# Two-layer modulated transformer encoder with three attention groups and gated feed-forward

A Trainium2 kernel in Tile, and a series of changes to it. Each change is traced through the code, then its result is given.

For each of two layers the kernel projects the activations, runs three attention groups, applies the output projection and a LayerNorm, then a gated feed-forward and a second LayerNorm. `wload` streams each weight block by `sy.dma_start` into a `raw` tile and splits it into `hi` and `lo` on the Scalar and Vector (or GpSimd) engines, and the Tensor engine accumulates both parts into PSUM banks tagged `g`, `s`, `pt` or `y`. `ada` streams the modulation weights through the same `raw` slots, reduces them on the Vector engine into `mods`, and is paced by `credit` and completed by `need`. Most activations live in two tagged sets of SBUF slots, 24 of `t1k` and 28 of `t2k`. Semaphores derived from the reads and writes of each tile order the engines, and `issue_after` adds a few issue-order edges.

## The inputs

The reference program's inputs, by name, type and shape:

~~~text
x: float32 [1, 256, 2048]
c: float32 [1, 2048]
w_ada: float32 [2, 2048, 12288]
b_ada: float32 [2, 12288]
w_in: float32 [2, 2048, 3648]
na_rpb: float32 [2, 4, 15, 31]
mla_q_norm: float32 [2, 512]
mla_kv_norm: float32 [2, 256]
mla_w_uq: float32 [2, 512, 1152]
mla_w_ukv: float32 [2, 256, 1536]
swa_sink: float32 [2, 6]
out_norm_g: float32 [2, 2048]
w_o: float32 [2, 2048, 2048]
ln1_g: float32 [2, 2048]
ln1_b: float32 [2, 2048]
w_gu: float32 [2, 2048, 11264]
w_down: float32 [2, 5632, 2048]
ln2_g: float32 [2, 2048]
ln2_b: float32 [2, 2048]
~~~

## The kernel

This version passes the check below.

~~~python
import math
from contextlib import ExitStack
import numpy as np
import concourse.bass as bass
import concourse.tile as tile
from concourse import mybir
from concourse._compat import with_exitstack
F32 = mybir.dt.float32
F32R = mybir.dt.float32r
AF = mybir.ActivationFunctionType
ALU = mybir.AluOpType
AX = mybir.AxisListType
PSUM = bass.MemoryType.PSUM
P = 128
D = 2048
S = 256
L = 2
KT = D // P
GRID_W = 64
WIN_COLS = 16
A_HEADS = 4
B_HEADS = 6
C_HEADS = 6
C_KV = 2
ROPE = 64
D_FF = 5632
NFF = D_FF // P
FFG = 4
GSZ = NFF // FFG
ALPHA = (2 * L) ** 0.25
LN_EPS = 1e-5
RMS_EPS = 1e-6
BIG = 1e30
SC_AC = 128 ** -0.5
SC_B = 192 ** -0.5
NVEC = 96 + 64 + 4 + 2 + 16
T2K, T1K = 28, 24
DEFER = 3
RATE = ((0.19, 0.15, 0.1), (0.12, 0.08, 0.08))
V_ADA, V_LN1G, V_LN1B, V_LN2G, V_LN2B = 0, 96, 112, 128, 144
V_QN, V_KVN, V_GN = 160, 164, 166
C_ID, C_FOLD, C_CS, C_MASK, C_ONES, C_DIST = 0, 128, 256, 512, 576, 704
NCONST = 1088
SLOPES = [float(np.float32(2.0 ** (-8.0 * (i + 1) / C_HEADS))) for i in range(C_HEADS)]
@with_exitstack
def tile_encoder(ctx: ExitStack, tc: tile.TileContext, xT, cB, w_ada, vecs, rpb, sink, consts,
                 w_in, w_va, w_vc, w_uq, w_ukv, w_o, w_gu, w_dn, out):
    nc = tc.nc
    pe, ve, ac, po, sy = nc.tensor, nc.vector, nc.scalar, nc.gpsimd, nc.sync
    cst = ctx.enter_context(tc.tile_pool(name="cst", bufs=1))
    wp = ctx.enter_context(tc.tile_pool(name="wp", bufs=1))
    sb = ctx.enter_context(tc.tile_pool(name="sb", bufs=1))
    ps = ctx.enter_context(tc.tile_pool(name="ps", bufs=1, space=PSUM))
    def t2k(name):
        return sb.tile([P, 512], F32, tag="t2k", bufs=T2K, name=name)
    def t2kr(name):
        return sb.tile([P, 512], F32R, tag="t2k", bufs=T2K, name=name)
    def t1k(name):
        return sb.tile([P, S], F32, tag="t1k", bufs=T1K, name=name)
    def tmp(name, tag="tmp", bufs=6):
        return sb.tile([P, S], F32, tag=tag, bufs=bufs, name=name)
    def small(name, n=2):
        return sb.tile([P, n], F32, tag="small", bufs=24, name=name)
    def pg(name):
        return ps.tile([P, 512], F32, tag="g", bufs=4, name=name)
    def pa(tag, bufs, name):
        return ps.tile([P, 512], F32, tag=tag, bufs=bufs, name=name)
    cs = cst.tile([P, NCONST], F32, name="cs")
    ident = cs[:, C_ID:C_ID + P]
    fold = cs[:, C_FOLD:C_FOLD + P]
    cossin = cs[:, C_CS:C_CS + S]
    maskc = cs[:, C_MASK:C_MASK + GRID_W]
    ones = cs[:, C_ONES:C_ONES + P]
    dist = cs[:, C_DIST:C_DIST + 384]
    cond = cst.tile([P, D], F32, name="cond")
    sy.dma_start(out=cond, in_=cB)
    vec = cst.tile([P, L * NVEC], F32, name="vec")
    sy.dma_start(out=vec, in_=vecs)
    sy.dma_start(out=cs, in_=consts)
    snk = cst.tile([P, L * C_HEADS], F32, name="snk")
    sy.dma_start(out=snk, in_=sink)
    nsnk = cst.tile([P, L * C_HEADS], F32, name="nsnk")
    ve.tensor_scalar(out=nsnk, in0=snk, scalar1=-1.0, scalar2=None, op0=ALU.mult)
    ac.activation(out=cond, in_=cond, func=AF.Silu)
    xspin = cst.tile([P, 512], F32R, name="xspin")
    ac.activation(out=xspin, in_=cond[:, :512], func=AF.Copy)
    eps_ln = cst.tile([P, 1], F32, name="eps_ln")
    ve.memset(eps_ln, LN_EPS)
    warm = cst.tile([P, 1], F32, name="warm")
    eps_rms = cst.tile([P, 1], F32, name="eps_rms")
    ve.memset(eps_rms, RMS_EPS)
    ax = cst.tile([P, KT, S], F32, name="ax")
    def vcol(l, c, n=1):
        return vec[:, l * NVEC + c:l * NVEC + c + n]
    mods = {}
    for l in range(L):
        for part in range(6):
            mods[l, part] = cst.tile([P, KT], F32, name=f"mod{l}_{part}")
    gate = [None]
    last_mm = [None]
    ada_pending = ([(0, p, k) for k in range(KT) for p in (1, 0)]
                   + [(0, 2, k) for k in range(KT)]
                   + [(0, p, k) for k in range(KT) for p in (4, 3)]
                   + [(0, 5, k) for k in range(KT)]
                   + [(1, p, k) for p in (1, 0, 2, 4, 3, 5) for k in range(KT)])
    def ada_finish(l, part, c0, n):
        m = mods[l, part][:, c0:c0 + n]
        b = vcol(l, V_ADA + part * KT + c0, n)
        plus = 0.0 if part in (0, 3) else 1.0
        ve.scalar_tensor_tensor(out=m, in0=m, scalar=plus, in1=b, op0=ALU.add, op1=ALU.add)
    def ada(n):
        for _ in range(n):
            if not ada_pending:
                return
            l, part, k = ada_pending.pop(0)
            w = wp.tile([P, D], F32, tag="raw", bufs=4, name=f"ada{l}_{part}_{k}")
            sy.dma_start(out=w, in_=w_ada[l, part * KT + k])
            with after(gate[0]), tc.high_priority(-1000):
                ve.tensor_tensor_reduce(out=w, in0=w, in1=cond, op0=ALU.mult, op1=ALU.add, scale=1.0,
                                        scalar=0.0, accum_out=mods[l, part][:, k:k + 1])
            if l == 0 and part in (0, 1, 3, 4):
                ada_finish(l, part, k, 1)
            elif k == KT - 1:
                ada_finish(l, part, 0, KT)
    credit = [0.0, 0.0]
    def need(l, part, k=KT - 1):
        while (l, part, k) in ada_pending:
            ada(1)
    def pace(us):
        credit[0] += credit[1] * us
        while credit[0] >= 1.0:
            credit[0] -= 1.0
            ada(1)
    uid = [0]
    def raw_ins(i):
        return i.ins if hasattr(i, "ins") else i
    def after(*ins):
        st = ExitStack()
        for i in ins:
            if i is not None:
                st.enter_context(tc.issue_after(i))
        return st
    def wload(src, cols, splits, gates=(), lo_eng=None):
        uid[0] += 1
        u = uid[0]
        pace(5.2 * cols / 2048)
        raw = wp.tile([P, 2048], F32, tag="raw", bufs=4, name=f"raw{u}")
        sy.dma_start(out=raw[:, :cols], in_=src)
        res = []
        c0 = 0
        for i, n in enumerate(splits):
            hi = wp.tile([P, 1024], F32R, tag="hi", bufs=4, name=f"hi{u}_{i}")
            lo = wp.tile([P, 1024], F32R, tag="lo", bufs=4, name=f"lo{u}_{i}")
            eng = lo_eng[i] if lo_eng else ve
            with after(*gates):
                ac.activation(out=hi[:, :n], in_=raw[:, c0:c0 + n], func=AF.Copy)
                eng.tensor_tensor(out=lo[:, :n], in0=raw[:, c0:c0 + n], in1=hi[:, :n].bitcast(F32),
                                  op=ALU.subtract)
            res.append((c0, n, hi, lo))
            c0 += n
        def get(c, n):
            for s0, m, hi, lo in res:
                if s0 <= c and c + n <= s0 + m:
                    return hi[:, c - s0:c - s0 + n], lo[:, c - s0:c - s0 + n]
            raise AssertionError
        return get
    def gemm_t(acc, get, c0, X, kts):
        for i, k in enumerate(kts):
            h, lo = get(c0 + i * P, P)
            pe.matmul(acc[:], lhsT=h, rhs=X[k][:], start=(i == 0), stop=False)
            last_mm[0] = raw_ins(pe.matmul(acc[:, :S], lhsT=lo, rhs=X[k][:, :S], start=False,
                                           stop=(i == len(kts) - 1)))
    def gemm_block(accs, src, X, gates=None, lo_eng=None):
        nb = len(accs)
        per = KT // nb
        for p_ in range(nb):
            g_ = gates[min(p_, 1)] if gates else ()
            get = wload(src[p_], 2048, (1024, 1024), g_, lo_eng if p_ else None)
            for j in range(per):
                k = p_ * per + j
                xk = X(k)
                for i, acc in enumerate(accs):
                    h, lo = get((j * nb + i) * P, P)
                    pe.matmul(acc[:], lhsT=h, rhs=xk[:], start=(k == 0), stop=False)
                    pe.matmul(acc[:, :S], lhsT=lo, rhs=xk[:, :S], start=False, stop=(k == KT - 1))
    def combine(acc, dst, scale=1.0):
        t = tmp(f"cmb{uid[0]}")
        if isinstance(scale, float):
            ac.activation(out=t, in_=acc[:, S:], func=AF.Copy, scale=scale)
        else:
            ac.activation(out=t, in_=acc[:, S:], func=AF.Identity, scale=scale)
        ve.scalar_tensor_tensor(out=dst, in0=acc[:, :S], scalar=scale, in1=t, op0=ALU.mult, op1=ALU.add)
    def split(u, dst):
        ac.activation(out=dst[:, :S], in_=u, func=AF.Copy)
        return ve.tensor_tensor(out=dst[:, S:], in0=u, in1=dst[:, :S].bitcast(F32), op=ALU.subtract)
    def token_stat(sums, n, cols, st):
        for j, s_ in enumerate(sums):
            for h in range(2):
                c = cols[j] + h
                last_mm[0] = raw_ins(pe.matmul(st[:, c:c + 1], lhsT=s_[:, h * P:(h + 1) * P], rhs=n, start=True,
                                               stop=True))
    inv = {}
    for nm in (512, 256, 768, 2048):
        inv[nm] = cst.tile([P, 1], F32, name=f"inv{nm}")
        ve.memset(inv[nm], 1.0 / nm)
    def rms_bcast(sumsq, n, name):
        st = pa("y", 1, f"st_{name}")
        token_stat([sumsq], inv[n], [0], st)
        r = small(f"r_{name}")
        ac.activation(out=r, in_=st[:, 0:2], func=AF.Sqrt, bias=eps_rms[:, 0:1], scale=1.0)
        ve.reciprocal(out=r, in_=r)
        dg = tmp(f"dg_{name}", "dg", 2)
        for h in range(2):
            ve.tensor_scalar(out=dg[:, h * P:(h + 1) * P], in0=ident, scalar1=r[:, h:h + 1], scalar2=None,
                             op0=ALU.mult)
        bc = pa("y", 1, f"bc_{name}")
        pe.matmul(bc[:, :S], lhsT=ones, rhs=dg[:], start=True, stop=True)
        return bc
    def acc_sq(acc_tile, src, first, name):
        if first:
            ac.activation(out=acc_tile, in_=src, func=AF.Square)
        else:
            t = tmp(name)
            ac.activation(out=t, in_=src, func=AF.Square)
            po.tensor_tensor(out=acc_tile, in0=acc_tile, in1=t, op=ALU.add)
    def attend(name, score, bias, nsink, sinkcol, V, vcol0, yacc):
        pace(3.0)
        sc = pa("s", 2, f"s_{name}")
        score(sc)
        mn = small(f"mn_{name}")
        rs = small(f"rs_{name}")
        pp = sb.tile([P, 2, S], F32, tag="pp", bufs=2, name=f"pp_{name}")
        dg = tmp(f"dg_{name}", "dg", 2)
        for t in range(2):
            st = sc[:, t * S:(t + 1) * S]
            if bias is None:
                ve.tensor_reduce(out=mn[:, t:t + 1], in_=st, axis=AX.X, op=ALU.min)
                src = st
            else:
                ve.tensor_tensor_reduce(out=pp[:, t], in0=st, in1=bias(t), op0=ALU.add, op1=ALU.min,
                                        scale=1.0, scalar=3.0e38, accum_out=mn[:, t:t + 1])
                src = pp[:, t]
            if nsink is not None:
                ve.tensor_tensor(out=mn[:, t:t + 1], in0=mn[:, t:t + 1], in1=nsink, op=ALU.min)
            ac.activation(out=pp[:, t], in_=src, func=AF.Exp, scale=-1.0, bias=mn[:, t:t + 1],
                          accum_out=rs[:, t:t + 1])
        if nsink is not None:
            es = small(f"es_{name}")
            ac.activation(out=es, in_=mn, func=AF.Exp, scale=1.0, bias=sinkcol)
            ve.tensor_tensor(out=rs, in0=rs, in1=es, op=ALU.add)
        ve.reciprocal(out=rs, in_=rs)
        ve.tensor_scalar(out=dg[:, :P], in0=ident, scalar1=rs[:, 0:1], scalar2=None, op0=ALU.mult)
        ac.activation(out=dg[:, P:], in_=ident, func=AF.Copy, scale=rs[:, 1:2])
        ptp = pa("pt", 1, f"ptp_{name}")
        for b in range(2):
            for t in range(2):
                pe.matmul(ptp[:, b * S + t * P:b * S + (t + 1) * P], lhsT=pp[:, t, b * P:(b + 1) * P],
                          rhs=dg[:, t * P:(t + 1) * P], start=True, stop=True)
        pt = sb.tile([P, 512], F32, tag="pts", bufs=2, name=f"pt_{name}")
        ac.activation(out=pt, in_=ptp, func=AF.Copy)
        for b in range(2):
            pe.matmul(yacc, lhsT=V[b][:, vcol0:vcol0 + P], rhs=pt[:, b * S:(b + 1) * S],
                      start=(b == 0), stop=(b == 1))
    def qk_score(q, k):
        def f(sc):
            for t in range(2):
                pe.matmul(sc[:, t * S:(t + 1) * S], lhsT=q[:, t * P:(t + 1) * P], rhs=k[:], start=True, stop=True)
        return f
    def first_x(k):
        ada(2)
        if k % 4 == 0:
            sy.dma_start(out=ax[:, k:k + 4], in_=xT[:, k:k + 4])
        u = tmp(f"u0_{k}")
        ac.activation(out=u, in_=ax[:, k], func=AF.Identity, scale=mods[0, 1][:, k:k + 1],
                      bias=mods[0, 0][:, k:k + 1])
        xk = t2kr(f"X0_{k}")
        split(u, xk)
        po.tensor_scalar(out=ax[:, k], in0=ax[:, k], scalar1=ALPHA, scalar2=None, op0=ALU.mult)
        return xk
    def rms_scale_split(raws, bc, gcol, name):
        res = []
        for i, r in enumerate(raws):
            ve.scalar_tensor_tensor(out=r, in0=r, scalar=gcol(i), in1=bc[:, :S], op0=ALU.mult, op1=ALU.mult)
            y = t2kr(f"{name}_{i}")
            split(r, y)
            res.append(y)
        return res
    def spin(name, n):
        d_ = pa("s", 2, f"spin{name}")
        with after(last_mm[0]):
            for _ in range(n):
                pe.matmul(d_[:], lhsT=xspin[:, :P], rhs=xspin[:], start=True, stop=True)
    def ln_and_next(l, which, s1, s2, last, q1, a1):
        gb = V_LN1G if which == 1 else V_LN2G
        spin(f"a{l}_{which}", 6)
        st = pa("y", 1, f"lnst{l}_{which}")
        token_stat([s1, s2], inv[2048], [0, 2], st)
        spin(f"b{l}_{which}", 6)
        m = sb.tile([P, 8], F32, tag="lnsm", bufs=2, name=f"lnm{l}_{which}")
        ac.activation(out=m[:, 4:6], in_=st[:, 0:2], func=AF.Square)
        ve.tensor_tensor(out=m[:, 4:6], in0=st[:, 2:4], in1=m[:, 4:6], op=ALU.subtract)
        ac.activation(out=m[:, 6:8], in_=m[:, 4:6], func=AF.Sqrt, bias=eps_ln[:, 0:1], scale=1.0)
        ve.reciprocal(out=m[:, 0:2], in_=m[:, 6:8])
        ve.scalar_tensor_tensor(out=m[:, 2:4], in0=st[:, 0:2], scalar=-1.0, in1=m[:, 0:2],
                                op0=ALU.mult, op1=ALU.mult)
        dg = sb.tile([P, 512], F32, tag="pts", bufs=2, name=f"lndg{l}_{which}")
        bcr = pa("pt", 1, f"lnbr{l}_{which}")
        bcn = pa("y", 1, f"lnbn{l}_{which}")
        for i in range(4):
            d_ = dg[:, i * P:(i + 1) * P]
            if i < 2:
                last_d = raw_ins(ve.tensor_scalar(out=d_, in0=ident, scalar1=m[:, i:i + 1], scalar2=None,
                                                  op0=ALU.mult))
            else:
                last_a = raw_ins(ac.activation(out=d_, in_=ident, func=AF.Copy, scale=m[:, i:i + 1]))
            if i % 2 == 1:
                last_mm[0] = raw_ins(pe.matmul((bcr if i == 1 else bcn)[:, :S], lhsT=ones,
                                               rhs=dg[:, (i - 1) * P:(i + 1) * P], start=True, stop=True))
        spin(f"c{l}_{which}", 7)
        gates = [(q1, a1), ()]
        if last:
            for k in range(KT):
                t = tmp(f"lt{l}_{which}_{k}")
                ve.tensor_tensor(out=t, in0=ax[:, k], in1=bcr[:, :S], op=ALU.mult)
                ve.tensor_tensor(out=t, in0=t, in1=bcn[:, :S], op=ALU.add)
                ac.activation(out=ax[:, k], in_=t, func=AF.Identity, scale=vcol(l, gb + k), bias=vcol(l, gb + KT + k))
                if k % 2 == 1:
                    sy.dma_start(out=out[:, k - 1:k + 1], in_=ax[:, k - 1:k + 1])
            return None, None, None
        sc_, sh_ = (mods[l, 4], mods[l, 3]) if which == 1 else (mods[l + 1, 1], mods[l + 1, 0])
        cf = cst.tile([P, 4, KT], F32, tag="cf", bufs=2, name=f"cf{l}_{which}")
        lg, lb = vcol(l, gb, KT), vcol(l, gb + KT, KT)
        def coef(k0, n):
            a_, b_ = cf[:, 0, k0:k0 + n], cf[:, 1, k0:k0 + n]
            po.tensor_tensor(out=a_, in0=lg[:, k0:k0 + n], in1=sc_[:, k0:k0 + n], op=ALU.mult)
            po.tensor_tensor(out=b_, in0=lb[:, k0:k0 + n], in1=sc_[:, k0:k0 + n], op=ALU.mult)
            po.tensor_tensor(out=b_, in0=b_, in1=sh_[:, k0:k0 + n], op=ALU.add)
        by_k = l == 0 and which == 1
        if not by_k:
            coef(0, KT)
        po.tensor_scalar(out=cf[:, 2], in0=lg, scalar1=ALPHA, scalar2=None, op0=ALU.mult)
        po.tensor_scalar(out=cf[:, 3], in0=lb, scalar1=ALPHA, scalar2=None, op0=ALU.mult)
        Xn = {}
        def make(k):
            if by_k:
                need(l, 4, k)
                need(l, 3, k)
                coef(k, 1)
            t = tmp(f"lt{l}_{which}_{k}")
            ve.tensor_tensor(out=t, in0=ax[:, k], in1=bcr[:, :S], op=ALU.mult)
            ve.tensor_tensor(out=t, in0=t, in1=bcn[:, :S], op=ALU.add)
            u = tmp(f"lu{l}_{which}_{k}")
            xk = t2kr(f"X{l}_{which}_{k}")
            g_, b_ = cf[:, 0, k:k + 1], cf[:, 1, k:k + 1]
            if k < 2:
                ac.activation(out=xk[:, :S], in_=t, func=AF.Identity, scale=g_, bias=b_)
                ve.tensor_scalar(out=u, in0=t, scalar1=g_, scalar2=b_, op0=ALU.mult, op1=ALU.add)
                i_ = ve.tensor_tensor(out=xk[:, S:], in0=u, in1=xk[:, :S].bitcast(F32), op=ALU.subtract)
            else:
                ac.activation(out=u, in_=t, func=AF.Identity, scale=g_, bias=b_)
                i_ = split(u, xk)
            po.tensor_scalar(out=ax[:, k], in0=t, scalar1=cf[:, 2, k:k + 1], scalar2=cf[:, 3, k:k + 1],
                             op0=ALU.mult, op1=ALU.add)
            if k == 1:
                gates[1] = (raw_ins(i_),)
            if k == KT - 1:
                gate[0] = raw_ins(i_)
            Xn[k] = xk
            return xk
        return make, Xn, gates
    def residual(l, acc, n, gate_, s1, s2, final, name):
        if final and n == KT - 1:
            for o in (0, S):
                ve.scalar_tensor_tensor(out=ax[:, n], in0=acc[:, o:o + S], scalar=gate_, in1=ax[:, n],
                                        op0=ALU.mult, op1=ALU.add)
        else:
            t = tmp(f"rt_{name}")
            ac.activation(out=t, in_=acc[:, S:], func=AF.Identity, scale=gate_)
            po.tensor_tensor(out=ax[:, n], in0=ax[:, n], in1=t, op=ALU.add)
            ve.scalar_tensor_tensor(out=ax[:, n], in0=acc[:, :S], scalar=gate_, in1=ax[:, n], op0=ALU.mult, op1=ALU.add)
        if final:
            if n == 0:
                ac.activation(out=s1, in_=ax[:, n], func=AF.Copy)
                ac.activation(out=s2, in_=ax[:, n], func=AF.Square)
            else:
                q = tmp(f"rq_{name}")
                i1 = ac.activation(out=q, in_=ax[:, n], func=AF.Square)
                (ve if n == KT - 1 else po).tensor_tensor(out=s1, in0=s1, in1=ax[:, n], op=ALU.add)
                d1 = ve.tensor_tensor(out=s2, in0=s2, in1=q, op=ALU.add)
                return raw_ins(d1), raw_ins(i1)
        return None
    allk = list(range(KT))
    made, X, gates = first_x, {}, None
    for l in range(L):
        def w_in_tile(n, dst, scale=1.0):
            get = wload(w_in[l, n], 2048, (1024, 1024))
            acc = pg(f"in{l}_{n}")
            gemm_t(acc, get, 0, X, allk)
            combine(acc, dst, scale)
        def v_proj(src, width, npieces, name):
            acc = [pg(f"v{name}{l}_{h}") for h in range(2)]
            per = KT // npieces
            for p_ in range(npieces):
                get = wload(src[l, p_], 2048, (1024, 1024))
                for j in range(per):
                    k = p_ * per + j
                    hi, lo = get(j * width, width)
                    for h in range(2):
                        xh = X[k][:, h * P:(h + 1) * P]
                        xl = X[k][:, S + h * P:S + (h + 1) * P]
                        o = acc[h][:, :width]
                        pe.matmul(o, lhsT=xh, rhs=hi, start=(k == 0), stop=False)
                        pe.matmul(o, lhsT=xh, rhs=lo, start=False, stop=False)
                        pe.matmul(o, lhsT=xl, rhs=hi, start=False, stop=(k == KT - 1))
                V = []
            for h in range(2):
                v = t2k(f"V{name}{l}_{h}")
                ac.activation(out=v[:, :width], in_=acc[h][:, :width], func=AF.Copy)
                V.append(v)
            return V
        qa = [t1k(f"qa{l}_{h}") for h in range(A_HEADS)]
        ka = [t1k(f"ka{l}_{h}") for h in range(A_HEADS)]
        nba = sb.tile([P, A_HEADS, 384], F32, tag="nba", bufs=1, name=f"nba{l}")
        sy.dma_start(out=nba, in_=rpb[l])
        if l == 0:
            accs = [pg(f"in{l}_{i}") for i in range(4)] + [pa("s", 2, f"in{l}_{i}") for i in (4, 5)]
            accs += [pa("pt", 1, f"in{l}_6"), pa("y", 1, f"in{l}_7")]
        else:
            accs = [pa("s", 2, f"in{l}_{i}") for i in (0, 1)] + [pg(f"in{l}_{i}") for i in (2, 3)]
        def x_of(k):
            X[k] = made(k)
            return X[k]
        gemm_block(accs, w_in[l], x_of, gates, None if l == 0 else (ve, po))
        credit[1] = RATE[l][0]
        for i, acc in enumerate(accs):
            combine(acc, qa[i] if i < A_HEADS else ka[i - A_HEADS], -SC_AC if i < A_HEADS else 1.0)
        for i in range(len(accs), 2 * A_HEADS):
            w_in_tile(i, ka[i - A_HEADS])
        for h in range(A_HEADS):
            nv = nba[:, h].rearrange("p (r c) -> p r c", c=GRID_W)
            ve.scalar_tensor_tensor(out=nv, in0=nv, scalar=-1.0,
                                    in1=maskc.unsqueeze(1).to_broadcast([P, 6, GRID_W]),
                                    op0=ALU.mult, op1=ALU.add)
        Va = v_proj(w_va, 512, 4, "a")
        Y = [None] * KT
        def group(name, heads, run_head, gofs, kofs):
            ys = []
            sq = t1k(f"sq{name}{l}")
            for h in range(heads):
                yp = pa("y", 1, f"y{name}{l}_{h}")
                run_head(h, yp[:, :S])
                y = t1k(f"yr{name}{l}_{h}")
                ac.activation(out=y, in_=yp[:, :S], func=AF.Copy)
                acc_sq(sq, y, h == 0, f"ysq{name}{l}_{h}")
                ys.append(y)
            bc = rms_bcast(sq, heads * P, f"{name}{l}")
            for i, y in enumerate(rms_scale_split(ys, bc, lambda i: vcol(l, V_GN + kofs + i), f"Y{name}{l}")):
                Y[kofs + i] = y
        def head_a(h, yacc):
            attend(f"a{l}_{h}", qk_score(qa[h], ka[h]),
                   lambda t: nba[:, h, (2 - 2 * t) * GRID_W:(6 - 2 * t) * GRID_W], None, None, Va, h * P, yacc)
        group("a", A_HEADS, head_a, 0, 0)
        cq = [t1k(f"cq{l}_{i}") for i in range(4)]
        ckv = [t1k(f"ckv{l}_{i}") for i in range(2)]
        kr = t1k(f"kr{l}")
        sqk = t1k(f"sqk{l}")
        sqq = t1k(f"sqq{l}")
        w_in_tile(22, kr)
        ve.tensor_tensor(out=kr, in0=kr, in1=cossin, op=ALU.mult)
        kpp = pa("pt", 1, f"kpp{l}")
        pe.matmul(kpp[:, :S], lhsT=fold, rhs=kr[:], start=True, stop=True)
        kpe = t1k(f"kpe{l}")
        ac.activation(out=kpe, in_=kpp[:, :S], func=AF.Copy)
        for i in range(2):
            w_in_tile(20 + i, ckv[i])
            acc_sq(sqk, ckv[i], i == 0, f"sqkt{l}_{i}")
        bc = rms_bcast(sqk, 256, f"kv{l}")
        Xkv = rms_scale_split(ckv, bc, lambda i: vcol(l, V_KVN + i), f"Xkv{l}")
        for i in range(4):
            w_in_tile(16 + i, cq[i])
            acc_sq(sqq, cq[i], i == 0, f"sqqt{l}_{i}")
        bc = rms_bcast(sqq, 512, f"q{l}")
        Xq = rms_scale_split(cq, bc, lambda i: vcol(l, V_QN + i), f"Xq{l}")
        get = wload(w_ukv[l, :, 0:1536], 1536, (768, 768))
        kn = []
        for h in range(B_HEADS):
            acc = pg(f"kn{l}_{h}")
            gemm_t(acc, get, h * 256, Xkv, [0, 1])
            k_ = t1k(f"kn{l}_{h}")
            combine(acc, k_)
            kn.append(k_)
        get = wload(w_ukv[l, :, 1536:3072], 1536, (768, 768))
        vb = sb.tile([P, 2, 768], F32, tag="nba", bufs=1, name=f"vb{l}")
        Vb = [vb[:, h] for h in range(2)]
        for h in range(2):
            for j in range(2):
                acc = pg(f"vb{l}_{h}_{j}")
                o = acc[:, :384]
                for k in range(2):
                    hi, lo = get(k * 768 + j * 384, 384)
                    xh = Xkv[k][:, h * P:(h + 1) * P]
                    xl = Xkv[k][:, S + h * P:S + (h + 1) * P]
                    pe.matmul(o, lhsT=xh, rhs=hi, start=(k == 0), stop=False)
                    pe.matmul(o, lhsT=xh, rhs=lo, start=False, stop=False)
                    pe.matmul(o, lhsT=xl, rhs=hi, start=False, stop=(k == 1))
                ac.activation(out=Vb[h][:, j * 384:(j + 1) * 384], in_=o, func=AF.Copy)
        qn, qp = [], []
        for g in range(3):
            get = wload(w_uq[l, g], 2048, (1024, 1024))
            for j in range(2):
                h = 2 * g + j
                acc = pg(f"qn{l}_{h}")
                gemm_t(acc, get, (2 * j) * 512, Xq, [0, 1, 2, 3])
                q_ = t1k(f"qn{l}_{h}")
                combine(acc, q_, -SC_B)
                qn.append(q_)
                acc = pg(f"qp{l}_{h}")
                gemm_t(acc, get, (2 * j + 1) * 512, Xq, [0, 1, 2, 3])
                q_ = t1k(f"qp{l}_{h}")
                combine(acc, q_, -SC_B)
                ve.tensor_tensor(out=q_, in0=q_, in1=cossin, op=ALU.mult)
                qp.append(q_)
        def head_b(h, yacc):
            def score(sc):
                for t in range(2):
                    o = sc[:, t * S:(t + 1) * S]
                    pe.matmul(o, lhsT=qn[h][:, t * P:(t + 1) * P], rhs=kn[h][:], start=True, stop=False)
                    pe.matmul(o, lhsT=qp[h][:, t * P:(t + 1) * P], rhs=kpe[:], start=False, stop=True)
            attend(f"b{l}_{h}", score, None, None, None, Vb, h * P, yacc)
        group("b", B_HEADS, head_b, 0, 4)
        qc = [t1k(f"qc{l}_{h}") for h in range(C_HEADS)]
        kc = [t1k(f"kc{l}_{h}") for h in range(C_KV)]
        for h in range(C_KV):
            w_in_tile(14 + h, kc[h])
        for h in range(C_HEADS):
            w_in_tile(8 + h, qc[h], -SC_AC)
        Vc = v_proj(w_vc, 256, 2, "c")
        def head_c(h, yacc):
            nb = sb.tile([P, 384], F32, tag="nbc", bufs=2, name=f"nbc{l}_{h}")
            po.tensor_scalar(out=nb, in0=dist, scalar1=SLOPES[h], scalar2=None, op0=ALU.mult)
            g = h // (C_HEADS // C_KV)
            attend(f"c{l}_{h}", qk_score(qc[h], kc[g]), lambda t: nb[:, (1 - t) * P:(1 - t) * P + S],
                   nsnk[:, l * C_HEADS + h:l * C_HEADS + h + 1], snk[:, l * C_HEADS + h:l * C_HEADS + h + 1],
                   Vc, g * P, yacc)
        group("c", C_HEADS, head_c, 0, 10)
        s1 = sb.tile([P, S], F32, tag="s1", bufs=1, name=f"s1_{l}_1")
        s2 = sb.tile([P, S], F32, tag="s2", bufs=1, name=f"s2_{l}_1")
        korder = list(range(KT))
        need(l, 2)
        for n in range(KT):
            if n == KT - 4:
                need(l, 3, KT - 1 if l else KT - 1 - DEFER)
                credit[1] = 0.0
            get = wload(w_o[l, n], 2048, (1024, 1024))
            acc = pg(f"o{l}_{n}")
            gemm_t(acc, get, 0, [Y[k] for k in korder], allk)
            r_ = residual(l, acc, n, mods[l, 2][:, n:n + 1], s1, s2, True, f"o{l}_{n}")
            if n == KT - 2:
                lastr = r_
        made, X, gates = ln_and_next(l, 1, s1, s2, False, *lastr)
        s1 = sb.tile([P, S], F32, tag="s1", bufs=1, name=f"s1_{l}_2")
        s2 = sb.tile([P, S], F32, tag="s2", bufs=1, name=f"s2_{l}_2")
        head = [pa("s", 2, f"gu{l}_{i // 2}_{i % 2}") for i in (0, 1)] + [pg(f"gu{l}_{i // 2}_{i % 2}") for i in (2, 3)]
        gemm_block(head, w_gu[l], made, gates, (ve, po))
        for g in range(FFG):
            credit[1] = RATE[l][1 if g == 0 else 2]
            H = []
            for j in range(GSZ):
                f = g * GSZ + j
                hs = []
                for w in range(2):
                    if f < 2:
                        acc = head[2 * f + w]
                    else:
                        get = wload(w_gu[l, 2 * f + w], 2048, (1024, 1024))
                        acc = pg(f"gu{l}_{f}_{w}")
                        gemm_t(acc, get, 0, X, allk)
                    u = t1k(f"gu{l}_{f}_{w}")
                    combine(acc, u)
                    hs.append(u)
                ac.activation(out=hs[0], in_=hs[0], func=AF.Silu)
                ve.tensor_tensor(out=hs[1], in0=hs[0], in1=hs[1], op=ALU.mult)
                hk = t2kr(f"H{l}_{f}")
                split(hs[1], hk)
                H.append(hk)
            c1 = (GSZ + 1) // 2
            need(l, 5)
            credit[1] = RATE[l][2]
            for n in range(KT):
                if g == FFG - 1 and n == 2:
                    ac.activation(out=warm, in_=eps_ln, func=AF.Sqrt)
                if g == FFG - 1 and n == KT - 5:
                    if l + 1 < L:
                        need(l + 1, 0)
                        need(l + 1, 1)
                    credit[1] = 0.0
                get = wload(w_dn[l, g, n], GSZ * P, (c1 * P, (GSZ - c1) * P))
                acc = pg(f"dn{l}_{g}_{n}")
                gemm_t(acc, get, 0, H, list(range(GSZ)))
                r_ = residual(l, acc, n, mods[l, 5][:, n:n + 1], s1, s2, g == FFG - 1, f"dn{l}_{g}_{n}")
                if n == KT - 2:
                    lastr = r_
        made, X, gates = ln_and_next(l, 2, s1, s2, l == L - 1, *lastr)
_OUT = (P, KT, S)
def _feature_cols(a):
    a = np.asarray(a)
    return a.reshape(-1, P).T
def _lhs_tiles(w):
    k, n = w.shape
    t = w.reshape(k // P, P, n // P, P).transpose(2, 1, 0, 3)
    return np.ascontiguousarray(t).reshape(n // P, P, k)
def _k_outer(t):
    n = t.shape[0]
    return t.reshape(n, P, KT, P).transpose(1, 2, 0, 3).reshape(P, n, D).transpose(1, 0, 2).copy()
def _pack(inp):
    f = {k: np.asarray(v) for k, v in inp.items()}
    a = {}
    a["xT"] = np.ascontiguousarray(f["x"][0].T.reshape(KT, P, S).transpose(1, 0, 2))
    a["cB"] = np.ascontiguousarray(np.broadcast_to(f["c"].reshape(1, D), (P, D)))
    a["w_ada"] = np.ascontiguousarray(f["w_ada"].transpose(0, 2, 1)).reshape(L, 96, P, D)
    vecs = []
    for l in range(L):
        for nm in ("b_ada", "ln1_g", "ln1_b", "ln2_g", "ln2_b", "mla_q_norm", "mla_kv_norm", "out_norm_g"):
            vecs.append(_feature_cols(f[nm][l]))
    a["vecs"] = np.ascontiguousarray(np.concatenate(vecs, axis=1))
    nrel = 2 * WIN_COLS - 1
    pad = np.zeros((L, A_HEADS, 15, 2 * GRID_W - 1), np.float32)
    lo = GRID_W - WIN_COLS
    pad[..., lo:lo + nrel] = f["na_rpb"]
    rel = np.arange(GRID_W)[None, :] - np.arange(GRID_W)[:, None] + GRID_W - 1
    toep = pad[..., rel]
    halves = [toep[:, :, 5 - j:11 - j].transpose(0, 3, 1, 2, 4) for j in range(2)]
    a["rpb"] = np.ascontiguousarray(np.concatenate(halves, axis=1)).reshape(L, P, A_HEADS, 384)
    a["sink"] = np.ascontiguousarray(np.broadcast_to(f["swa_sink"].reshape(1, L * C_HEADS), (P, L * C_HEADS)))
    con = np.zeros((P, NCONST), np.float32)
    con[:, C_ID:C_ID + P] = np.eye(P)
    con[:, C_FOLD:C_FOLD + P] = np.tile(np.eye(ROPE), (2, 2))
    half = ROPE // 2
    invf = np.float32(10000.0) ** (-np.arange(half, dtype=np.float32) / np.float32(half))
    ang = np.arange(S, dtype=np.float32)[None, :] * invf[:, None].astype(np.float32)
    co, si = np.cos(ang), np.sin(ang)
    con[:, C_CS:C_CS + S] = np.concatenate([co, co, -si, si], axis=0)
    col = np.arange(GRID_W)
    c0 = np.clip(col - WIN_COLS // 2, 0, GRID_W - WIN_COLS)
    inside = (col[None, :] >= c0[:, None]) & (col[None, :] < c0[:, None] + WIN_COLS)
    con[:, C_MASK:C_MASK + GRID_W] = np.tile(np.where(inside, 0.0, BIG), (2, 1))
    con[:, C_ONES:C_ONES + P] = 1.0
    dist = np.abs(np.arange(P)[:, None] - (np.arange(384)[None, :] - P)).astype(np.float32)
    con[:, C_DIST:C_DIST + 384] = np.where(dist <= P, dist, np.float32(1e34))
    a["consts"] = con
    w_in, w_va, w_vc, w_uq, w_ukv, w_o, w_gu, w_dn = [], [], [], [], [], [], [], []
    korder = list(range(KT))
    for l in range(L):
        w = f["w_in"][l]
        b0, c0_ = 1536, 1536 + 832
        kr = w[:, b0 + 768:b0 + 832]
        krs = np.concatenate([kr, kr[:, half:], kr[:, :half]], axis=1)
        wt = np.concatenate([w[:, 0:1024], w[:, c0_:c0_ + 1024], w[:, b0:b0 + 768], krs], axis=1)
        t = _lhs_tiles(wt)
        nb = 8 if l == 0 else 4
        t[:nb] = _k_outer(t[:nb])
        w_in.append(t)
        va = w[:, 1024:1536].reshape(4, 4, P, 512).transpose(0, 2, 1, 3)
        w_va.append(va.reshape(4, P, 2048))
        vc = w[:, c0_ + 1024:c0_ + 1280].reshape(2, 8, P, 256).transpose(0, 2, 1, 3)
        w_vc.append(vc.reshape(2, P, 2048))
        uq = f["mla_w_uq"][l].reshape(512, B_HEADS, 192)
        pe_ = uq[:, :, 128:]
        uq = np.concatenate([uq, pe_[:, :, half:], pe_[:, :, :half]], axis=2).reshape(512, B_HEADS * 256)
        t = _lhs_tiles(uq).reshape(3, 4, P, 512).transpose(0, 2, 1, 3)
        w_uq.append(t.reshape(3, P, 2048))
        ukv = f["mla_w_ukv"][l].reshape(256, B_HEADS, 256)
        kn = _lhs_tiles(np.ascontiguousarray(ukv[:, :, :128]).reshape(256, 768)).transpose(1, 0, 2).reshape(P, 1536)
        vv = np.ascontiguousarray(ukv[:, :, 128:]).reshape(2, P, 768).transpose(1, 0, 2).reshape(P, 1536)
        w_ukv.append(np.concatenate([kn, vv], axis=1))
        wo = f["w_o"][l].reshape(KT, P, D)[korder].reshape(D, D)
        w_o.append(_lhs_tiles(wo))
        g = _lhs_tiles(f["w_gu"][l]).reshape(2, NFF, P, D)
        g = np.ascontiguousarray(g.transpose(1, 0, 2, 3)).reshape(2 * NFF, P, D)
        g[:4] = _k_outer(g[:4])
        w_gu.append(g)
        d = f["w_down"][l].reshape(FFG, GSZ, P, KT, P).transpose(0, 3, 2, 1, 4)
        w_dn.append(d.reshape(FFG, KT, P, GSZ * P))
    for nm, ls in (("w_in", w_in), ("w_va", w_va), ("w_vc", w_vc), ("w_uq", w_uq), ("w_ukv", w_ukv),
                   ("w_o", w_o), ("w_gu", w_gu), ("w_dn", w_dn)):
        a[nm] = np.ascontiguousarray(np.stack(ls))
    return a
_ORDER = ["xT", "cB", "w_ada", "vecs", "rpb", "sink", "consts", "w_in", "w_va", "w_vc", "w_uq",
          "w_ukv", "w_o", "w_gu", "w_dn"]
def kernel(**inputs):
    import concourse.bacc as bacc
    from concourse.bass_utils import run_bass_kernel_spmd
    packed = _pack(inputs)
    nc = bacc.Bacc("TRN2", target_bir_lowering=False, num_devices=1)
    arrays, args = {}, []
    for nm in _ORDER:
        arr = packed[nm]
        arrays[f"in_{nm}"] = arr
        args.append(nc.dram_tensor(f"in_{nm}", arr.shape, mybir.dt.from_np(arr.dtype), kind="ExternalInput").ap())
    args.append(nc.dram_tensor("out_0", _OUT, F32, kind="ExternalOutput").ap())
    with tile.TileContext(nc) as tc:
        tile_encoder(tc, *args)
    r = run_bass_kernel_spmd(nc, [arrays], core_ids=[0])
    o = np.asarray(r.results[0]["out_0"])
    return np.ascontiguousarray(o.transpose(2, 1, 0)).reshape(1, S, D)
~~~

## The check

Each version is built for the chip and then run in the instruction-level simulator with its race detector on. The run must end, and the outputs must be finite and agree with the reference within bounds. A version can fail by a data race (a PSUM bank conflict among them), a semaphore race, a deadlock, NaN or inf, wrong values, a read of memory that it has not written, or a refusal by the build. The simulator fills memory that was never written with NaN and refuses most reads of bytes that still belong to an earlier tile. Tile gives a tile its slot at its first write; tiles of one tag take their slots in the order in which the code first writes them, while other ready work may be reordered; a deadlock over slots is found when the kernel is built.

## Change 1, to the kernel above

~~~diff
--- before.py
+++ after.py
@@ -86,7 +86,6 @@
     ac.activation(out=xspin, in_=cond[:, :512], func=AF.Copy)
     eps_ln = cst.tile([P, 1], F32, name="eps_ln")
     ve.memset(eps_ln, LN_EPS)
-    warm = cst.tile([P, 1], F32, name="warm")
     eps_rms = cst.tile([P, 1], F32, name="eps_rms")
     ve.memset(eps_rms, RMS_EPS)
     ax = cst.tile([P, KT, S], F32, name="ax")
@@ -115,7 +114,7 @@
             l, part, k = ada_pending.pop(0)
             w = wp.tile([P, D], F32, tag="raw", bufs=4, name=f"ada{l}_{part}_{k}")
             sy.dma_start(out=w, in_=w_ada[l, part * KT + k])
-            with after(gate[0]), tc.high_priority(-1000):
+            with after(gate[0]):
                 ve.tensor_tensor_reduce(out=w, in0=w, in1=cond, op0=ALU.mult, op1=ALU.add, scale=1.0,
                                         scalar=0.0, accum_out=mods[l, part][:, k:k + 1])
             if l == 0 and part in (0, 1, 3, 4):
@@ -474,13 +473,11 @@
         for i in range(2):
             w_in_tile(20 + i, ckv[i])
             acc_sq(sqk, ckv[i], i == 0, f"sqkt{l}_{i}")
-        bc = rms_bcast(sqk, 256, f"kv{l}")
-        Xkv = rms_scale_split(ckv, bc, lambda i: vcol(l, V_KVN + i), f"Xkv{l}")
         for i in range(4):
             w_in_tile(16 + i, cq[i])
             acc_sq(sqq, cq[i], i == 0, f"sqqt{l}_{i}")
-        bc = rms_bcast(sqq, 512, f"q{l}")
-        Xq = rms_scale_split(cq, bc, lambda i: vcol(l, V_QN + i), f"Xq{l}")
+        bc = rms_bcast(sqk, 256, f"kv{l}")
+        Xkv = rms_scale_split(ckv, bc, lambda i: vcol(l, V_KVN + i), f"Xkv{l}")
         get = wload(w_ukv[l, :, 0:1536], 1536, (768, 768))
         kn = []
         for h in range(B_HEADS):
@@ -504,6 +501,8 @@
                     pe.matmul(o, lhsT=xh, rhs=lo, start=False, stop=False)
                     pe.matmul(o, lhsT=xl, rhs=hi, start=False, stop=(k == 1))
                 ac.activation(out=Vb[h][:, j * 384:(j + 1) * 384], in_=o, func=AF.Copy)
+        bc = rms_bcast(sqq, 512, f"q{l}")
+        Xq = rms_scale_split(cq, bc, lambda i: vcol(l, V_QN + i), f"Xq{l}")
         qn, qp = [], []
         for g in range(3):
             get = wload(w_uq[l, g], 2048, (1024, 1024))
@@ -587,8 +586,6 @@
             need(l, 5)
             credit[1] = RATE[l][2]
             for n in range(KT):
-                if g == FFG - 1 and n == 2:
-                    ac.activation(out=warm, in_=eps_ln, func=AF.Sqrt)
                 if g == FFG - 1 and n == KT - 5:
                     if l + 1 < L:
                         need(l + 1, 0)
~~~

The change drops the `warm` tile and its `Sqrt` activation, takes `tc.high_priority(-1000)` off the `ada` reduction, and moves the normalisations giving `Xkv` and `Xq` later. Two things are to be checked: whether the `t1k` and `t2k` slots cover `ckv`, `cq`, `sqk` and `sqq` over their longer lives, and whether the `ada` reductions at normal priority still free `raw` slots without a circular wait.

`kr`, `kpe`, two `ckv`, `sqk`, `sqq` and four `cq` are written before the moved pairs. `kr` ends at the `kpp` matmul, so nine `t1k` tiles are live after `cq[3]`. The `Xkv` pair ends `sqk` and `ckv`; six `kn` beside `kpe`, `sqq` and `cq` make 12. The `Xq` pair precedes the first `qn`, so twelve `qn` and `qp` join `kpe` and six `kn`: 19 of 24. In `t2k`, 16 `X`, four `Y` and two `Xkv` are 22. `Xkv` is last read in the `Vb` loops, so `Xq` makes 16 + 4 + 4 = 24 of 28.

Each `raw` tile has its readers traced before the next `raw` tile is filled: `tensor_tensor_reduce` in `ada`, or the `hi` and `lo` pair in `wload`. A `wload` takes two of four `hi` and `lo` slots, and the matmuls that free them are traced before the next `wload`. `after(gate[0])` names an instruction traced earlier, or none. Every wait therefore points back in code order, and priority only chooses among ready work.

Verdict: it passes the check.

Result: the version passed the check.

## Change 2, on top of change 1

~~~diff
--- before.py
+++ after.py
@@ -43,7 +43,7 @@
 NCONST = 1088
 SLOPES = [float(np.float32(2.0 ** (-8.0 * (i + 1) / C_HEADS))) for i in range(C_HEADS)]
 @with_exitstack
-def tile_encoder(ctx: ExitStack, tc: tile.TileContext, xT, cB, w_ada, vecs, rpb, sink, consts,
+def tile_encoder(ctx: ExitStack, tc: tile.TileContext, xT, cB, cC, w_ada, w_adag, vecs, rpb, sink, consts,
                  w_in, w_va, w_vc, w_uq, w_ukv, w_o, w_gu, w_dn, out):
     nc = tc.nc
     pe, ve, ac, po, sy = nc.tensor, nc.vector, nc.scalar, nc.gpsimd, nc.sync
@@ -82,6 +82,9 @@
     nsnk = cst.tile([P, L * C_HEADS], F32, name="nsnk")
     ve.tensor_scalar(out=nsnk, in0=snk, scalar1=-1.0, scalar2=None, op0=ALU.mult)
     ac.activation(out=cond, in_=cond, func=AF.Silu)
+    condc = cst.tile([P, KT], F32, name="condc")
+    sy.dma_start(out=condc, in_=cC)
+    ac.activation(out=condc, in_=condc, func=AF.Silu)
     xspin = cst.tile([P, 512], F32R, name="xspin")
     ac.activation(out=xspin, in_=cond[:, :512], func=AF.Copy)
     eps_ln = cst.tile([P, 1], F32, name="eps_ln")
@@ -519,6 +522,12 @@
                 combine(acc, q_, -SC_B)
                 ve.tensor_tensor(out=q_, in0=q_, in1=cossin, op=ALU.mult)
                 qp.append(q_)
+        qc = [t1k(f"qc{l}_{h}") for h in range(C_HEADS)]
+        kc = [t1k(f"kc{l}_{h}") for h in range(C_KV)]
+        for h in range(C_KV):
+            w_in_tile(14 + h, kc[h])
+        for h in range(C_HEADS):
+            w_in_tile(8 + h, qc[h], -SC_AC)
         def head_b(h, yacc):
             def score(sc):
                 for t in range(2):
@@ -527,12 +536,6 @@
                     pe.matmul(o, lhsT=qp[h][:, t * P:(t + 1) * P], rhs=kpe[:], start=False, stop=True)
             attend(f"b{l}_{h}", score, None, None, None, Vb, h * P, yacc)
         group("b", B_HEADS, head_b, 0, 4)
-        qc = [t1k(f"qc{l}_{h}") for h in range(C_HEADS)]
-        kc = [t1k(f"kc{l}_{h}") for h in range(C_KV)]
-        for h in range(C_KV):
-            w_in_tile(14 + h, kc[h])
-        for h in range(C_HEADS):
-            w_in_tile(8 + h, qc[h], -SC_AC)
         Vc = v_proj(w_vc, 256, 2, "c")
         def head_c(h, yacc):
             nb = sb.tile([P, 384], F32, tag="nbc", bufs=2, name=f"nbc{l}_{h}")
@@ -614,6 +617,8 @@
     a = {}
     a["xT"] = np.ascontiguousarray(f["x"][0].T.reshape(KT, P, S).transpose(1, 0, 2))
     a["cB"] = np.ascontiguousarray(np.broadcast_to(f["c"].reshape(1, D), (P, D)))
+    a["cC"] = np.ascontiguousarray(f["c"].reshape(KT, P).T)
+    a["w_adag"] = np.ascontiguousarray(f["w_ada"][0][:, 2 * D:3 * D]).reshape(KT, P, D)
     a["w_ada"] = np.ascontiguousarray(f["w_ada"].transpose(0, 2, 1)).reshape(L, 96, P, D)
     vecs = []
     for l in range(L):
@@ -682,7 +687,7 @@
                    ("w_o", w_o), ("w_gu", w_gu), ("w_dn", w_dn)):
         a[nm] = np.ascontiguousarray(np.stack(ls))
     return a
-_ORDER = ["xT", "cB", "w_ada", "vecs", "rpb", "sink", "consts", "w_in", "w_va", "w_vc", "w_uq",
+_ORDER = ["xT", "cB", "cC", "w_ada", "w_adag", "vecs", "rpb", "sink", "consts", "w_in", "w_va", "w_vc", "w_uq",
           "w_ukv", "w_o", "w_gu", "w_dn"]
 def kernel(**inputs):
     import concourse.bacc as bacc
~~~

The change moves the `kc` and `qc` projections ahead of `group("b", ...)` and adds inputs `cC` and `w_adag`, of which only `cC` is loaded, into `condc`. Two things are to be checked: whether the 24 `t1k` slots let `qc` be written while `kn`, `qn`, `qp` and `kpe` await `head_b`, and whether `_ORDER`, `_pack` and the `tile_encoder` signature agree.

At the moved lines `kpe`, six `kn`, six `qn` and six `qp` are live: 19 of 24. Two `kc` and `qc[0]` to `qc[2]` fill `t1k`, and the `combine` of `qc[3]` must wait. The score of head 0 reads `qn[0]`, `kn[0]`, `qp[0]` and `kpe`, all written, and writes an `s` bank, while the waiting `qc` results hold at most three of four `g` banks and three of six `tmp`. The score needs no new `t1k` tile, so as ready work it may go ahead. It frees three slots, and 27 − 3 = 24 admits `qc[5]`. Head 0's `yr` then needs head 1's score, which has the second `s` bank and frees three more; with `yr` and `sq` the count is 23. Each later head frees three and adds one.

`_ORDER` and the signature both read `xT, cB, cC, w_ada, w_adag, vecs` and then the same eleven names, and `kernel` passes them by position. `_pack` gives `cC` shape (128, 16), matching `condc`, and `w_adag` shape (16, 128, 2048). The DMA fills `condc` before its in-place `Silu`.

Verdict: it passes the check.

Result: the version passed the check.

## Change 3, to the kernel above

~~~diff
--- before.py
+++ after.py
@@ -140,10 +140,13 @@
             if i is not None:
                 st.enter_context(tc.issue_after(i))
         return st
-    def wload(src, cols, splits, gates=(), lo_eng=None):
+    def wload(src, cols, splits, gates=None, lo_eng=None):
         uid[0] += 1
         u = uid[0]
-        pace(5.2 * cols / 2048)
+        credit[0] += credit[1]
+        while credit[0] >= 1.0:
+            credit[0] -= 1.0
+            ada(1)
         raw = wp.tile([P, 2048], F32, tag="raw", bufs=4, name=f"raw{u}")
         sy.dma_start(out=raw[:, :cols], in_=src)
         res = []
@@ -152,7 +155,7 @@
             hi = wp.tile([P, 1024], F32R, tag="hi", bufs=4, name=f"hi{u}_{i}")
             lo = wp.tile([P, 1024], F32R, tag="lo", bufs=4, name=f"lo{u}_{i}")
             eng = lo_eng[i] if lo_eng else ve
-            with after(*gates):
+            with after(*(gates[i] if gates else ())):
                 ac.activation(out=hi[:, :n], in_=raw[:, c0:c0 + n], func=AF.Copy)
                 eng.tensor_tensor(out=lo[:, :n], in0=raw[:, c0:c0 + n], in1=hi[:, :n].bitcast(F32),
                                   op=ALU.subtract)
@@ -174,8 +177,7 @@
         nb = len(accs)
         per = KT // nb
         for p_ in range(nb):
-            g_ = gates[min(p_, 1)] if gates else ()
-            get = wload(src[p_], 2048, (1024, 1024), g_, lo_eng if p_ else None)
+            get = wload(src[p_], 2048, (1024, 1024), gates if p_ == 0 else None, lo_eng)
             for j in range(per):
                 k = p_ * per + j
                 xk = X(k)
@@ -224,7 +226,6 @@
             ac.activation(out=t, in_=src, func=AF.Square)
             po.tensor_tensor(out=acc_tile, in0=acc_tile, in1=t, op=ALU.add)
     def attend(name, score, bias, nsink, sinkcol, V, vcol0, yacc):
-        pace(3.0)
         sc = pa("s", 2, f"s_{name}")
         score(sc)
         mn = small(f"mn_{name}")
~~~

The change makes each `wload` add a flat `credit[1]`, drops `pace` from `attend`, and in `gemm_block` applies `gates` per split of the first piece and `lo_eng` to every piece. Two things are to be checked: whether the `need` calls finish every `mods` column before it is read, and whether the `issue_after` edges and the `hi` and `lo` slot order form no cycle.

`ada_pending` is popped from the front, and `need` repeats `ada(1)` until its entry has gone. `first_x` pops two per `k` with `credit[1]` at 0.0, matching the leading `(1, 0)` pairs. `need(l, 2)` precedes the `w_o` loop, and `need(l, 3, ...)` stands at `n == KT - 4`; in layer 0 `make` completes parts 4 and 3 per `k` before `coef(k, 1)`, and in layer 1 part 4 precedes part 3 in the list. `need(l, 5)` precedes the `w_dn` loop, and parts 0 and 1 of layer 1 are forced at `n == KT - 5`. The credit only brings reductions forward from these points.

`gemm_block` calls `wload` for piece 0 before `X(k)` runs `make`, so `gates[0]` is `(q1, a1)` and `gates[1]` is `()`. `q1` and `a1` come from `residual` at `n == KT - 2`, traced earlier. Each `wload` takes two of four `hi` and two of four `lo` slots, and their matmuls are traced before the next `wload`. With `po` the second `lo` still reads the same SBUF tiles. Every edge points backwards, so no cycle forms.

Verdict: it passes the check.

Result: the version passed the check.

## Change 4, on top of change 2

~~~diff
--- before.py
+++ after.py
@@ -110,11 +110,36 @@
         b = vcol(l, V_ADA + part * KT + c0, n)
         plus = 0.0 if part in (0, 3) else 1.0
         ve.scalar_tensor_tensor(out=m, in0=m, scalar=plus, in1=b, op0=ALU.add, op1=ALU.add)
+    rows = [None]
+    def ada_pe(k):
+        w = wp.tile([P, D], F32, tag="raw", bufs=4, name=f"adag_{k}")
+        sy.dma_start(out=w, in_=w_adag[k])
+        if k == 0:
+            rows[0] = pg("adag")
+        for j in range(4):
+            pe.matmul(rows[0][32 * j:32 * j + 1, :], lhsT=condc[:, k:k + 1], rhs=w[:, 512 * j:512 * (j + 1)],
+                      start=(k == 0), stop=(k == KT - 1))
+        if k < KT - 1:
+            return
+        row = sb.tile([P, 512], F32, tag="pts", bufs=2, name="adagrow")
+        col = pa("y", 1, "adagcol")
+        for j in range(4):
+            ac.activation(out=row[32 * j:32 * j + 1, :], in_=rows[0][32 * j:32 * j + 1, :], func=AF.Copy)
+        for j in range(KT):
+            p0, c0 = 32 * (j // 4), (j % 4) * P
+            pe.matmul(col[:, j:j + 1], lhsT=row[p0:p0 + 1, c0:c0 + P], rhs=ones[p0:p0 + 1, 0:1], start=True,
+                      stop=True)
+        g_ = mods[0, 2]
+        ve.scalar_tensor_tensor(out=g_[:], in0=col[:, :KT], scalar=1.0, in1=vcol(0, V_ADA + 2 * KT, KT),
+                                op0=ALU.add, op1=ALU.add)
     def ada(n):
         for _ in range(n):
             if not ada_pending:
                 return
             l, part, k = ada_pending.pop(0)
+            if (l, part) == (0, 2):
+                ada_pe(k)
+                continue
             w = wp.tile([P, D], F32, tag="raw", bufs=4, name=f"ada{l}_{part}_{k}")
             sy.dma_start(out=w, in_=w_ada[l, part * KT + k])
             with after(gate[0]):
@@ -536,6 +561,12 @@
                     pe.matmul(o, lhsT=qp[h][:, t * P:(t + 1) * P], rhs=kpe[:], start=False, stop=True)
             attend(f"b{l}_{h}", score, None, None, None, Vb, h * P, yacc)
         group("b", B_HEADS, head_b, 0, 4)
+        qc = [t1k(f"qc{l}_{h}") for h in range(C_HEADS)]
+        kc = [t1k(f"kc{l}_{h}") for h in range(C_KV)]
+        for h in range(C_KV):
+            w_in_tile(14 + h, kc[h])
+        for h in range(C_HEADS):
+            w_in_tile(8 + h, qc[h], -SC_AC)
         Vc = v_proj(w_vc, 256, 2, "c")
         def head_c(h, yacc):
             nb = sb.tile([P, 384], F32, tag="nbc", bufs=2, name=f"nbc{l}_{h}")
~~~

The change computes `mods[0, 2]` by matmuls in `ada_pe` instead of vector reductions and adds `kc` and `qc` projections after `group("b", ...)` beside those before it. Two things are to be checked: whether the one-partition slices of `rows[0]`, `row` and `ones` at `32 * j` give the right gate columns in `col`, and whether the `t1k` slots admit both sets of `kc` and `qc`.

For each `k`, four matmuls with `lhsT=condc[:, k:k + 1]` write one partition at `32 * j`, each in its own quadrant of the `adag` bank. After 16 trips partition `32 * j` holds gate features from 512·j. `p0, c0 = 32 * (j // 4), (j % 4) * P` picks features from 128·j for column `j`, so the indices are right.

Columns 0 to 3 of `col` have `p0` = 0, and column 4 has `p0` = 32: another row tile. Both matmuls write all 128 partitions of the single `y` bank. The one at `j` = 4 waits for the `ac.activation` filling `row[32:33]`, and nothing makes it wait for `j` = 3 on the same engine. The Trainium skill's page "PSUM — Partial Sum Buffer" says that different row tiles cannot write one bank together, that software must order them, and that one-column writes give silently wrong sums.

The first `kc` and `qc` end at their own `combine`, since `head_c` reads the rebound names. That peaks at 20 of 24, and the second set needs 8. The slots hold, while columns 3 and 4 of `col` race.

Verdict: it fails with a data race.

Result: the version failed with a data race.

~~~text
PsumBankConflict: PSUM bank conflict (core 0): PE WRITE(adagcol_1667) and the earlier PE WRITE(adagcol_1667) both use PSUM bank 7, partitions 0-31, and nothing orders them: the earlier instruction is PE instruction #772 and engine PE is only synchronized with PE instructions through #762. PSUM collision: two Tensor Engine matmuls from different row tiles (stationary operands at SBUF partitions 0 and 32, tiling mode 32x128) write the same PSUM bank quadrant (partitions 0-127 and 0-127) without ordering. The PE array runs different row tiles of one tiling mode concurrently; on trn2 this is NRT error 1004 (PSUM_COLLISION) at 4 or more fp32 columns per matmul and silently wrong sums at 1-2 columns. Order the two with a semaphore wait, or put them on different banks. (neuron-cc's scheduler fences such pairs, in a pass concourse does not run; Tile serializes the accesses to each PSUM bank.)
[cut]
~~~
